# A change to a kernel

A Trainium2 kernel in raw Bass. Each change is traced through the code before it is run; then its result is given, and at the end why.

## The inputs

From the reference program:

~~~python
D_MODEL = 1024
BATCH = 1
SEQ = 1024
DEPTH = 1
CHUNK = 64
Q_BLOCK = 128
HEAD_DIM = D_MODEL // 16
NEG_INF = -1e30
H_A = 4
H_IDX = 4
D_IDX = HEAD_DIM // 2
TOPK_MAX = 256
H_B = 4
CONV_K = 4
H_C = 4
N_PREV_CHUNKS = 8
MAX_REL_PAST = 128
N_REL = CHUNK + MAX_REL_PAST
H_D = 4
DQ_D = HEAD_DIM // 2
W_A = H_A * HEAD_DIM
W_B = H_B * HEAD_DIM
W_C = H_C * HEAD_DIM
W_D = H_D * 2 * DQ_D
W_BRANCH = W_A
N_BRANCH = 4
COL_SIZES = (W_A, W_A, W_A, H_IDX * D_IDX, D_IDX, H_IDX,
             W_B, W_B, W_B, H_B, H_B, W_B,
             W_C, W_C, W_C,
             W_D, W_D, W_D)
C_IN = sum(COL_SIZES)
N_GROUPS = 4
EXPERTS_PER_GROUP = 8
N_EXPERTS = N_GROUPS * EXPERTS_PER_GROUP
TOP_K_INNER = 2
F_EXPERT = D_MODEL // 2
MOE_BLOCK = 128
kernel_name = 'hybrid_gated_dsa_mlstm_band_diffattn_hmoe'
_drawn_inputs = setup_inputs
def setup_inputs(seed: int = 0) -> dict:
    key = jax.random.key(seed)
    ks = jax.random.split(key, 24)
    f32 = jnp.float32
    nl = DEPTH
    def nrm(k, shape, scale):
        return jax.random.normal(k, shape, f32) * scale
    return {
        'x': nrm(ks[0], (BATCH, SEQ, D_MODEL), 1.0),
        'norm_mix_g': 1.0 + nrm(ks[1], (nl, D_MODEL), 0.01),
        'w_in': nrm(ks[2], (nl, D_MODEL, C_IN), D_MODEL ** -0.5),
        'conv_w': nrm(ks[3], (nl, CONV_K, 2 * W_B), CONV_K ** -0.5),
        'conv_b': nrm(ks[4], (nl, 2 * W_B), 0.01),
        'mlstm_i_bias': nrm(ks[5], (nl, H_B), 0.1),
        'mlstm_f_bias': jnp.linspace(3.0, 6.0, H_B, dtype=f32)[None, :] + nrm(ks[6], (nl, H_B), 0.1),
        'mlstm_norm_g': 1.0 + nrm(ks[7], (nl, W_B), 0.01),
        'relpos_bias': nrm(ks[8], (nl, H_C, N_REL), 0.1),
        'diff_lambda': nrm(ks[9], (nl, 4, DQ_D), 0.1),
        'diff_norm_g': 1.0 + nrm(ks[10], (nl, W_D), 0.01),
        'w_branch': nrm(ks[11], (nl, N_BRANCH, W_BRANCH, D_MODEL), W_BRANCH ** -0.5),
        'w_gate': nrm(ks[12], (nl, D_MODEL, N_BRANCH * D_MODEL), D_MODEL ** -0.5),
        'w_out': nrm(ks[13], (nl, D_MODEL, D_MODEL), (N_BRANCH * D_MODEL) ** -0.5),
        'norm_ffn_g': 1.0 + nrm(ks[14], (nl, D_MODEL), 0.01),
        'router_group_w': nrm(ks[15], (nl, D_MODEL, N_GROUPS), D_MODEL ** -0.5),
        'router_group_b': nrm(ks[16], (nl, N_GROUPS), 0.01),
        'router_expert_w': nrm(ks[17], (nl, D_MODEL, N_EXPERTS), D_MODEL ** -0.5),
        'router_expert_b': nrm(ks[18], (nl, N_EXPERTS), 0.01),
        'expert_w1': nrm(ks[19], (nl, N_EXPERTS, D_MODEL, F_EXPERT), D_MODEL ** -0.5),
        'expert_w3': nrm(ks[20], (nl, N_EXPERTS, D_MODEL, F_EXPERT), D_MODEL ** -0.5),
        'expert_w2': nrm(ks[21], (nl, N_EXPERTS, F_EXPERT, D_MODEL), F_EXPERT ** -0.5),
        'final_norm_g': 1.0 + nrm(ks[22], (D_MODEL,), 0.01),
    }
def setup_inputs(seed=0):
    import zlib
    import numpy as np
    out = dict(_drawn_inputs(seed))
    spreads = {}
    factors = {'norm_mix_g': 2.824,
     'conv_b': 27.349,
     'mlstm_i_bias': 64.0,
     'mlstm_norm_g': 45.869,
     'relpos_bias': 8.0,
     'diff_lambda': 4.0,
     'diff_norm_g': 27.688,
     'router_group_b': 31.801,
     'router_expert_b': 11.526,
     'final_norm_g': 31.862,
     'norm_ffn_g': 5.579}
    for name, (base, spread) in spreads.items():
        noise = np.random.default_rng([zlib.crc32(name.encode()), seed]).standard_normal(out[name].shape)
        drawn = base * np.exp(spread * noise) if base else spread * noise
        out[name] = jnp.asarray(drawn.astype(out[name].dtype))
    for name, factor in factors.items():
        out[name] = (out[name] * factor).astype(out[name].dtype)
    return out
~~~

## The kernel

This version passes the check below. Parts that the changes do not touch are left out, as marked.

~~~python
from contextlib import ExitStack
import concourse.bass as bass
from concourse import mybir
F32 = mybir.dt.float32
F32R = mybir.dt.float32r
I32 = mybir.dt.int32
U32 = mybir.dt.uint32
ALU = mybir.AluOpType
ACT = mybir.ActivationFunctionType
AX = mybir.AxisListType
P = 128
SEQ = 1024
DM = 1024
NT = SEQ // P
KC = DM // P
CH = 64
HD = 64
NH = 4
W = NH * HD
# ... lines 20 to 25 left out
BAND = 640
GW = W + 3 * NH
# ... lines 28 to 51 left out
    sem, count = chain
# ... lines 53 to 57 left out
def build(nc, a):
    ctx = ExitStack()
    with ctx:
        first = 16512
        ctx.enter_context(nc.sbuf_tensor("sbuf_room", [P, 207 * 256], F32))
        def sb(name, shape, at_kb, dt=F32):
            return nc.alloc_sbuf_tensor_at(name, shape, dt, offset=first + int(at_kb * KB))
        early = []
        def sem(name):
            return nc.alloc_semaphore(name=name)
        def early_sem(name):
            early.append(sem(name))
# ... lines 70 to 73 left out
        s.sb, s.sem, s.dram = sb, sem, dram
        s.dve_chain, s.act_chain, s.pool_chain = ((sem(n), [0]) for n in ("dve_chain", "act_chain", "pool_chain"))
        s.psum = ctx.enter_context(nc.psum_tensor("psum", [P, 8, 512], F32))
        s.ident = sb("ident", [P, P], 204)
        s.h_hi, s.h_lo = sb("h_hi", [P, KC, SEQ], 0, F32R), sb("h_lo", [P, KC, SEQ], 32, F32R)
        s.q1, s.k1, s.v1 = sb("q1", [P, 2, SEQ], 64), sb("k1", [P, 2, SEQ], 72), sb("v1", [P, NT, W], 80)
        s.vB = sb("vB", [P, NT, NH, HD + 1], 80)
        s.q2, s.k2, s.v2 = sb("q2", [P, 2, SEQ], 88.25), sb("k2", [P, 2, SEQ], 96.25), sb("v2", [P, NT, W], 104.25)
        s.oB = sb("oB", [P, NT, W], 112.25)
# ... lines 83 to 103 left out
        def split_high(act, i):
            act.wait_ge(s.w_in[i % 2], 16 * (i // 2 + 1))
            nc.scalar.activation(s.w_hi[i % 2][:, :, :], s.w[i % 2][:, :, :], ACT.Copy).then_inc(s.w_high_done, 1)
# ... lines 107 to 137 left out
        s.sem = early_sem
        project(nc, a, s)
        attend(nc, a, s)
        s.sem = late_sem = sem
# ... lines 142 to 160 left out
        s.wa = [[sb(f"wa{j}_{q}", [P, 2, 2, FE], (96, 0)[j] + 8 * q) for q in range(4)] for j in range(2)]
        s.wd = [[sb(f"wd{j}_{q}", [P, 2, DM], 128 + 16 * j + 8 * q) for q in range(2)] for j in range(2)]
        s.wa_in = [[sem(f"wa_in{j}_{q}") for q in range(4)] for j in range(2)]
        s.wa_lo = [[sb(f"wa_lo{j}_{q}", [P, 2, 2, FE], (96, 0)[j] + 8 * q, F32R) for q in range(4)] for j in range(2)]
# ... lines 165 to 169 left out
        s.wb_in = [[sem(f"wb_in{j}_{q}") for q in range(2)] for j in range(2)]
# ... lines 171 to 177 left out
        s.sem = fresh_sem
        mix(nc, a, s)
        routing = route(nc, a, s)
        s.sem = late_sem
        expert = experts(nc, a, s)
        combination = combine(nc, a, s)
        with nc.Block() as block:
            @block.sync
            def _(sp):
# ... lines 187 to 190 left out
            def _(pool):
# ... lines 192 to 195 left out
            def _(pe):
# ... lines 197 to 199 left out
            def _(act):
# ... lines 201 to 204 left out
            def _(dve):
# ... lines 206 to 209 left out
def project(nc, a, s):
    sb, sem, psum = s.sb, s.sem, s.psum
# ... lines 212 to 217 left out
    v_buf = [sb(f"v_buf{i}", [P, 2 * W], 187.25 + 2 * i) for i in range(2)]
# ... lines 219 to 231 left out
    kt = sb("kt", [P, NT, W], 147.25)
# ... lines 233 to 246 left out
    s.gainB, s.gainD = sb("gainB", [P, W], 197.25), sb("gainD", [P, W], 198.25)
# ... lines 248 to 283 left out
        kind, slot = (0, i - T_QC) if i < T_QA else (1, i - T_QA)
        return s.spill[kind, :, slot * SEQ:(slot + 1) * SEQ]
    with nc.Block() as block:
        @block.sync
        def _(sp):
# ... lines 289 to 319 left out
            for t in range(NT):
                sp.wait_ge(tok_taken, 2 * NT + t + 1)
                for kind in range(2):
                    at = 4 * SEQ + t * W
                    sp.dma_start(s.spill[1 - kind, :, at:at + W], v_buf[t % 2][:, kind * W:(kind + 1) * W]
# ... lines 325 to 339 left out
        def _(pool):
            pool.memset(eps[:, :], EPS).then_inc(eps_ready, 1)
            pool.memset(s.ident[:, :], 0.0).then_inc(ident_ready, 1)
            pool.wait_ge(ident_ready, 1)
            pool.affine_select(out=s.ident[:, :], in_=s.ident[:, :], compare_op=ALU.not_equal, fill=1.0,
# ... lines 345 to 369 left out
        def _(act):
            link = chained(act, s.act_chain)
            def h_out(t):
                for q in range(2):
                    act.wait_ge(xT_ready, 2 * t + q + 1)
                    nc.scalar.activation(s.h_hi[:, 4 * q:4 * q + 4, t * P:(t + 1) * P],
                                         psum[:, (2 * t + q) % 4, :].rearrange("p (c n) -> p c n", n=P),
                                         ACT.Copy).then_inc(h_high, 1)
            def tok_out(t):
                act.wait_ge(tok_ready, t + 1)
                nc.scalar.activation(s.g12[:, t, :], psum[:, 4 + t % 4, W:GW], ACT.Copy)
                nc.scalar.activation(s.oB[:, t, :], psum[:, 4 + t % 4, 0:W], ACT.Copy).then_inc(tok_taken, 1)
            act.wait_ge(eps_ready, 1)
            link(nc.scalar.activation(rstd[:, NT - 1:NT], eps[:, 0:1], ACT.Sqrt))
            for t in range(NT + 4):
# ... lines 385 to 393 left out
                if t == 1:
                    for q in range(2):
                        act.wait_ge(w12_in[q], 16)
                        nc.scalar.activation(w12_hi[:, 4 * q:4 * q + 4, :], w12[:, 4 * q:4 * q + 4, :],
                                             ACT.Copy).then_inc(w12_high, 1)
# ... lines 399 to 416 left out
            def v_high(c):
                act.wait_ge(wv_in, 16 * (c + 1))
                for q in range(4):
                    nc.scalar.activation(wv_hi[:, 2 * q:2 * q + 2, :], wv[:, 2 * q:2 * q + 2, :],
                                         ACT.Copy).then_inc(wv_high, 1)
            v_high(0)
            for n in range(4):
                s.after_tile(act, n // 2)
                nc.scalar.activation(idx_qk[:, n // 2, (n % 2) * 512:(n % 2 + 1) * 512], psum[:, n, :],
                                     ACT.Copy).then_inc(idx_proj_taken, 1)
            s.split_high(act, 2)
            n = 0
            for b in idx_blocks:
                for h in range(NH):
# ... lines 431 to 440 left out
                    if n % 3 == 2:
                        t = n // 3
                        act.wait_ge(tok_ready, NT + t + 1)
                        nc.scalar.activation(s.vB[:, t, :, 0:HD],
                                             psum[:, t % 4, 0:W].rearrange("p (h d) -> p h d", d=HD), ACT.Copy)
                        nc.scalar.activation(s.v2[:, t, :], psum[:, t % 4, W:2 * W], ACT.Copy).then_inc(tok_taken, 1)
                    n += 1
            act.wait_ge(gate_cols, 1)
            nc.scalar.activation(s.a_tok[:, :, :], psum[:, 4, 0:NT * NH].rearrange("p (t h) -> p t h", h=NH),
                                 ACT.Copy).then_inc(gate_cols_taken, 1)
# ... lines 451 to 453 left out
            def tile_out(i):
# ... lines 455 to 464 left out
                nc.scalar.activation(dst, psum[:, bank:bank + 2, :].rearrange("p a b -> p (a b)"),
                                     ACT.Copy).then_inc(proj_taken, 1)
# ... lines 467 to 471 left out
            def v_out(t):
# ... lines 473 to 475 left out
                nc.scalar.activation(v_buf[t % 2][:, :], psum[:, t % 4, :], ACT.Copy).then_inc(tok_taken, 1)
# ... lines 477 to 485 left out
            for n in range(NT // 2):
                act.wait_ge(prep_ready, n + 2)
                nc.scalar.activation(kt[:, 2 * n:2 * n + 2, :].rearrange("p t n -> p (t n)"),
                                     psum[:, n % 2, :], ACT.Copy).then_inc(prep_taken, 1)
# ... lines 490 to 504 left out
        def _(dve):
# ... lines 506 to 707 left out
        def _(pe):
# ... lines 709 to 720 left out
            def turn(t):
                pe.wait_ge(normed, t + 1)
                for q in range(2):
# ... lines 724 to 726 left out
                    for c in range(4):
                        ins = nc.tensor.transpose(psum[:, n % 4, c * P:(c + 1) * P],
                                                  xs[:, t, (4 * q + c) * P:(4 * q + c + 1) * P], s.ident[:, :])
# ... lines 730 to 741 left out
            for g in range(2):
                for t in range(NT):
                    ins = nc.tensor.transpose(psum[0:NH, 4 + 2 * g + t // 4, (t % 4) * P:(t % 4 + 1) * P],
                                              s.g12[:, t, NH * (g + 1):NH * (g + 2)], s.ident[:, :])
# ... lines 746 to 749 left out
            def b_ends():
# ... lines 751 to 754 left out
                for t in range(NT):
                    ins = nc.tensor.transpose(psum[:, 3, (NT + t) * NH:(NT + t + 1) * NH],
                                              s.negm[:, t * P:(t + 1) * P], s.ident[0:NH, 0:NH])
                ins.then_inc(prep_ready, 1)
            def b_keys(n):
# ... lines 760 to 763 left out
                for q in range(4):
                    b, c = 2 * n + q // 2, q % 2
                    ins = nc.tensor.transpose(psum[:, n % 2, q * P:(q + 1) * P],
                                              s.k1[:, c, b * P:(b + 1) * P], s.ident[:, :])
# ... lines 768 to 863 left out
            for g in range(2):
                for t in range(NT):
                    at = (g * NT + t) * NH
                    ins = nc.tensor.transpose(psum[:, 4, at:at + NH], rows[g][:, t * P:(t + 1) * P],
                                              s.ident[0:NH, 0:NH])
# ... lines 869 to 885 left out
def attend(nc, a, s):
    sb, sem, psum = s.sb, s.sem, s.psum
    pbuf = [sb(f"pbuf{i}", [P, SEQ], 139.25 + 4 * i) for i in range(4)]
    pt = [sb(f"pt{i}", [P, 512], 155.25 + 2 * i) for i in range(4)]
    sq = sb("sq", [P, NT * NH, HD], 163.25)
    bias = sb("bias", [P, NH, BAND], 112.25)
    mask01 = sb("mask01", [P, 3 * P], 202)
    zeros = sb("zeros", [CAP, DM], 191.25)
    gate_out = [sb(f"gate_out{i}", [P, 512], 187.25 + 2 * i) for i in range(2)]
    s.yT_again = yT_again = [sb("yT_again0", [P, 2, SEQ], 80), sb("yT_again1", [P, 2, SEQ], 72)]
    s.yA = sb("yA", [P, 2, SEQ], 112.25)
    out_of = {"C": s.q1, "A": s.yA}
    q_of = {"B": s.q1, "D": s.q2, "C": s.q1, "A": s.q2}
    k_of = {"B": s.k1, "D": s.k2, "C": s.k1, "A": s.k2}
    gainD, lam = s.gainD, s.lam
    stat = sb("stat", [P, 4, 8], 205.125)
    sums = sb("sums", [P, 2, NH, 2], 205.25)
    inv = sb("inv", [P, NH], 205.375)
    ms = sb("msD", [P, NT * NH], 205.625)
    eps = sb("eps2", [P, 1], 205.875)
    far_of = {"q": sb("q_far", [P, 2, 512], 163.25), "k": sb("k_far", [P, 2, 512], 167.25)}
    far_in = sem("far_in")
    bias_in = sem("bias_in")
    scores_ready, stats_ready, exp_done = sem("scores_ready"), sem("stats_ready"), sem("exp_done")
    diff_ready, pt_ready, pt_copied = sem("diff_ready"), sem("pt_ready"), sem("pt_copied")
    pv_done, out_normed = sem("pv_done"), sem("out_normed")
    squares_summed, roots, y_ready = sem("squares_summed"), sem("roots"), s.y_ready
    gain_ready, band_ready = s.gain_ready, sem("band_ready")
    aneg_ready, mask_ready = sem("aneg_ready"), sem("mask_ready")
    zeros_ready, zeros_stored, gate_taken = sem("zeros_ready"), sem("zeros_stored"), sem("gate_taken")
# ... lines 916 to 921 stand in the diff
    b_units = [(b, h) for b in range(NT) for h in range(NH)]
    units = [(kind, b, h) for kind in "DCA" for b, h in b_units]
    NU = len(units)
    def keys(kind, b):
        k0 = max(0, b - BAND // P + 1) if kind == "C" else 0
        return k0, b + 1 - k0
    def slots(u):
        return (0, 1) if units[u][0] == "D" else (u % 2,)
    def bufs(u):
        return (2 * (u % 2), 2 * (u % 2) + 1) if units[u][0] == "D" else (u % 4,)
    def before(u, of):
        mine = set(of(u))
        return max((v for v in range(u) if mine & set(of(v))), default=None)
    groups = []
    for u, (kind, b, h) in enumerate(units):
        together = 1 if kind == "D" else 2
        if u % together:
            continue
        k0, nk = keys(kind, b)
        for g0 in range(0, nk, 4):
            for r in range(together):
                groups.append((u + r, g0, min(4, nk - g0), g0 + 4 >= nk))
        if u % NB == Y_AT.get(kind):
            groups += [({"D": "B", "C": "D"}[kind], g, 4, False) for g in range(4)]
    ready_after = {g[0]: i + 1 for i, g in enumerate(groups)}
    pv_after, _m = {}, 0
    for g in groups:
        if not isinstance(g[0], str):
            _m += 1
            pv_after[g[0]] = _m
    copied_by = {g[0]: i + 1 for i, g in enumerate(groups) if isinstance(g[0], str)}
    BURST = 3 * KC
    def gates_before(u):
        return BURST * u if u <= NB else BURST * NB + BURST // 2 * (u - NB)
    burst_after = {u: gates_before(u + 1) // BURST - 1 for u in range(NU) if gates_before(u + 1) % BURST == 0}
    def unit_of(t):
        return 2 * t if t <= NB // 2 else NB + 4 * (t - NB // 2)
    high_at = {unit_of(t - 1) + (1 if t <= NB // 2 else 2): NTT + t for t in range(2, NGT)}
    low_at = {unit_of(t - 1) + (2 if t <= NB // 2 else 4): NTT + t for t in range(2, NGT)}
# ... lines 961 to 963 left out
    for kind, _, _ in units:
        n_exp.append(n_exp[-1] + (2 if kind == "D" else 1))
# ... lines 966 to 971 left out
    with nc.Block() as block:
        @block.sync
        def _(sp):
            def bring(kind, done):
# ... lines 976 to 979 left out
                dst = s.v1 if kind == "C" else s.v2
# ... lines 981 to 986 left out
            for k in range(2 * NGT):
# ... lines 988 to 1001 left out
                for n, at in ((0, 12), (1, 41)):
                    if k == at:
                        sp.wait_ge(pt_copied, copied_by["BD"[n]])
# ... lines 1005 to 1008 left out
                if k == 54:
                    sp.wait_ge(out_normed, 2 * NT)
# ... lines 1011 to 1021 left out
        def _(pool):
# ... lines 1023 to 1033 left out
        def _(act):
            link = chained(act, s.act_chain)
            def gate_store(k):
# ... lines 1037 to 1039 left out
                nc.scalar.activation(gate_out[k % 2][:, :], psum[:, 7, :], ACT.Copy).then_inc(gate_taken, 1)
            at, m = [0], [0]
            def copy_group():
                what, g0, ng, last = groups[at[0]]
                act.wait_ge(pt_ready, at[0] + 1)
                src = psum[:, 4 + at[0] % 2, 0:ng * P]
                if isinstance(what, str):
                    c, t0 = g0 % 2, g0 // 2 * 4
                    dst = k_of[what][:, c, t0 * P:(t0 + 4) * P]
                else:
                    dst = pt[m[0] % 4][:, 0:ng * P]
                    if m[0] >= 4:
                        act.wait_ge(pv_done, m[0] - 3)
                    m[0] += 1
                nc.scalar.activation(dst, src, ACT.Copy).then_inc(pt_copied, 1)
                at[0] += 1
            def copy_strings():
                while at[0] < len(groups) and isinstance(groups[at[0]][0], str):
                    copy_group()
            def exp(u):
                kind, b, h = units[u]
                wd = keys(kind, b)[1] * P
                act.wait_ge(stats_ready, n_exp[u] + 1)
                buf = pbuf[bufs(u)[0]][:, 0:wd]
                nc.scalar.activation(buf, buf, ACT.Exp, bias=stat[:, u % 4, 0:1], scale=-1.0,
                                     accum_out=sums[:, b % 2, h, 0:1]).then_inc(exp_done, 1)
            def scale(u):
                wd = keys(*units[u][0:2])[1] * P
                buf = pbuf[bufs(u)[0]][:, 0:wd]
                act.wait_ge(inv_ready, u - NB + 1)
                nc.scalar.activation(buf, buf, ACT.Copy, scale=stat[:, u % 4, 6:7]).then_inc(scaled, 1)
            for u in range(NB + 1):
                if u < NB:
                    kind, b, h = units[u]
                    wd = keys(kind, b)[1] * P
                    prev = before(u, bufs)
                    if prev is not None:
                        act.wait_ge(pt_ready, ready_after[prev])
                    if h == 0 and u // NH >= 2:
                        act.wait_ge(out_normed, u // NH - 1)
                    act.wait_ge(stats_ready, n_exp[u] + 1)
                def diff_exp(r):
                    nc.scalar.activation(pbuf[bufs(u)[r]][:, 0:wd], slot_cols(r, wd), ACT.Exp,
                                         bias=stat[:, u % 4, 2 + r:3 + r], scale=DI ** -0.5,
                                         accum_out=sums[:, b % 2, h, r:r + 1]).then_inc(exp_done, 1)
                if u < NB:
                    diff_exp(0)
                while u and (isinstance(groups[at[0]][0], str) or groups[at[0]][0] < u):
                    copy_group()
                if u < NB:
                    act.wait_ge(stats_ready, n_exp[u] + 2)
# ... lines 1091 to 1096 stand in the diff
                exp(u)
            for u in (NB, NB + 1):
                scale(u)
            for u in range(NB, NU, 2):
                if u == NB + 6:
                    act.wait_ge(squares_summed, 1)
                    act.wait_ge(aneg_ready, 1)
                    nc.scalar.activation(ms[:, :], ms[:, :], ACT.Sqrt, bias=eps[:, 0:1],
                                         scale=1.0 / HD).then_inc(roots, 1)
                copy_group()
                copy_group()
                if u + 2 < NU:
                    exp(u + 2)
                    exp(u + 3)
                if keys(*units[u][0:2])[1] > 4:
                    copy_group()
                    copy_group()
                if u + 2 < NU:
                    scale(u + 2)
                    scale(u + 3)
                gate_store(burst_after[u + 1])
                copy_strings()
                for v in (u + 2, u + 3):
                    if v in high_at:
                        s.split_high(act, high_at[v])
                if u == NU - 4:
                    act.wait_ge(mix_in, 64)
                    nc.scalar.activation(s.wb_hi[0][:, :, :, :], s.wb[0][:, :, :, :], ACT.Copy).then_inc(wb_split, 1)
        @block.vector
        def _(dve):
# ... lines 1127 to 1133 stand in the diff
                                          ).then_inc(out_normed, 1)
# ... lines 1135 to 1143 stand in the diff
                dve.wait_ge(exp_done, 2 * v + 2)
                link(nc.vector.reciprocal(stat[:, v % 4, 4:5], sums[:, b % 2, h, 1:2]))
                link(nc.vector.scalar_tensor_tensor(out=stat[:, v % 4, 5:6], in0=stat[:, v % 4, 4:5],
                                                    scalar=sums[:, b % 2, h, 0:1], in1=lam[:, 4:5],
                                                    op0=ALU.mult, op1=ALU.mult))
                p0, p1 = (pbuf[k][:, 0:wd] for k in bufs(v))
                nc.vector.scalar_tensor_tensor(out=p0, in0=p1, scalar=stat[:, v % 4, 5:6], in1=p0,
                                               op0=ALU.mult, op1=ALU.add).then_inc(diff_ready, 1)
            def maxima(u):
                _, b, h = units[u]
                wd = width(b)
                for r in range(2):
                    dve.wait_ge(scores_ready, 2 * u + r + 1)
                    link(nc.vector.memset(psum[0:CH, 2 * r + (wd - CH) // 512, (wd - CH) % 512:
                                               (wd - CH) % 512 + CH], NEG))
                    link(nc.vector.reduce_max(stat[:, u % 4, r:r + 1], slot_cols(r, wd), AX.X))
                    nc.vector.tensor_scalar(stat[:, u % 4, 2 + r:3 + r], stat[:, u % 4, r:r + 1],
                                            -DI ** -0.5, None, ALU.mult).then_inc(stats_ready, 1)
            def masked(u):
                kind, b, h = units[u]
                wd = keys(kind, b)[1] * P
                dve.wait_ge(scores_ready, NB + u + 1)
                dve.wait_ge(pt_ready, ready_after[before(u, bufs)])
                if kind == "C":
                    dve.wait_ge(band_ready, 1)
                    add = bias[:, h, BAND - wd:BAND]
                elif b < 2:
                    dve.wait_ge(mask_ready, 1)
                    add = mask01[:, b * P:b * P + wd]
# ... lines 1173 to 1179 left out
            def inverse(u):
                _, b, h = units[u]
                dve.wait_ge(exp_done, n_exp[u + 1])
                nc.vector.reciprocal(stat[:, u % 4, 6:7], sums[:, b % 2, h, 0:1]).then_inc(inv_ready, 1)
            def more(u):
                heads = q_of["D"][:, :, :].rearrange("p c (n d) -> p (c n) d", d=HD)
                h = u % NH
                if u == NB + 2:
                    link(nc.vector.tensor_tensor(sq[:, :, :], heads, heads, ALU.mult))
                elif u == NB + 3:
                    nc.vector.tensor_reduce(out=ms[:, :], in_=sq[:, :, :], axis=AX.X, op=ALU.add
                                            ).then_inc(squares_summed, 1)
                elif u == NB + 8:
                    dve.wait_ge(roots, 1)
                    link(nc.vector.reciprocal(ms[:, :], ms[:, :]))
                    link(nc.vector.tensor_tensor(heads, heads, ms[:, :].unsqueeze(2).to_broadcast([P, NT * NH, HD]),
                                                 ALU.mult))
                elif u == NB + 9:
                    yy = q_of["D"][:, :, :].rearrange("p c (t n) -> p c t n", n=P)
                    nc.vector.tensor_tensor(yy, yy, gainD[:, :].rearrange("p (c n) -> p c n", c=2).unsqueeze(2)
                                            .to_broadcast([P, 2, NT, P]), ALU.mult).then_inc(y_ready, 1)
                else:
                    s.select(link, early_selects.get(u, 3) if u < NB else 2 if u < 2 * NB or h == 0 else 1)
            for u in range(NB):
                if u:
                    differ(u - 1)
                maxima(u)
                if u in low_at:
                    s.split_low(dve, low_at[u])
                more(u)
                if u in norm_at:
                    norm(norm_at[u])
            differ(NB - 1)
            for u in range(NB, NU, 2):
                masked(u)
                masked(u + 1)
                inverse(u)
                inverse(u + 1)
                if u in norm_at:
                    norm(norm_at[u])
                for v in (u, u + 1):
                    if v in low_at:
                        s.split_low(dve, low_at[v])
                for v in (u, u + 1):
                    more(v)
            dve.wait_ge(wb_split, 1)
            nc.vector.tensor_tensor(s.wb_lo[0][:, :, :, :], s.wb[0][:, :, :, :],
                                    s.wb_hi[0][:, :, :, :].bitcast(F32), ALU.subtract)
            norm(3 * NT - 1)
        @block.tensor
        def _(pe):
            def head(x, h, t0, n):
                r = HD * (h % 2)
                return x[r:r + HD, h // 2, t0 * P:(t0 + n) * P]
            def score(first, count):
                kind, b, h = units[first]
                k0, nk = keys(kind, b)
                if kind == "D" and (b, h) == (4, 0):
                    pe.wait_ge(far_in, 64)
                if first == NB:
                    pe.wait_ge(c_in, 48)
                if first == 2 * NB:
                    pe.wait_ge(a_in, 48)
                places = [(u, r, slot) for u in range(first, first + count) for r, slot in enumerate(slots(u))]
                for c0 in range(0, nk * P, 512):
                    c1 = min(nk * P, c0 + 512)
                    for u, r, slot in places:
                        h, prev = units[u][2], before(u, slots)
                        if c0 == 0 and prev is not None:
                            if units[prev][0] == "D":
                                pe.wait_ge(exp_done, n_exp[prev] + (r + 1 if kind == "D" else 2))
                            else:
                                pe.wait_ge(stats_ready, n_exp[prev + 1])
                        q, k, q0 = q_of[kind], k_of[kind], 0
                        if kind == "D":
                            row, rows = DI * (2 * (h % 2) + r), DI
                            if c0:
                                q, k, q0, row = far_of["q"], far_of["k"], 512, (row + HD) % P
                        else:
                            row, rows = HD * (h % 2), HD
                        ins = nc.tensor.matmul(psum[:, 2 * slot + c0 // 512, 0:c1 - c0],
                                               q[row:row + rows, h // 2, b * P - q0:(b + 1) * P - q0],
                                               k[row:row + rows, h // 2, k0 * P + c0 - q0:k0 * P + c1 - q0],
# ... lines 1263 to 1294 stand in the diff
                    half, k, r = g // BURST % 2, n // 3, n % 3
                    if g % (2 * BURST) == 0:
                        pe.wait_ge(s.w_low_done, NTT + t + 1)
                    if n == 0 and g:
                        pe.wait_ge(gate_taken, g // BURST)
                    w, x = ((s.w_hi[t % 2], s.h_hi), (s.w_hi[t % 2], s.h_lo), (s.w_lo[t % 2], s.h_hi))[r]
                    ins = nc.tensor.matmul(psum[:, 7, :], w[:, k, :], x[:, k, half * 512:(half + 1) * 512],
                                           start=(n == 0), stop=(n == BURST - 1))
                    if n == BURST - 1:
                        ins.then_inc(s.gate_ready, 1)
            score(0, 1)
            gate(0, BURST // 2)
            waiting, weighed = [], [0]
            def weigh_waiting():
# ... lines 1309 to 1315 stand in the diff
                    ins = nc.tensor.transpose(psum[:, 4 + i % 2, j * P:(j + 1) * P],
                                              pbuf[bufs(what)[0]][:, (g0 + j) * P:(g0 + j + 1) * P], s.ident[:, :])
                ins.then_inc(pt_ready, 1)
            def pair(i):
                u = groups[i][0]
                part = BURST // 3
# ... lines 1322 to 1327 stand in the diff
                    turn(i + r)
                weigh_waiting()
                gate(gates_before(u) + part, part)
                if not groups[i][3]:
                    for r in range(2):
                        pe.wait_ge(pt_copied, i + 2 + r - 1)
                        turn(i + 2 + r)
                    waiting.append(i)
                    weigh_waiting()
                    i += 2
                waiting.append(i)
                gate(gates_before(u) + 2 * part, part)
            for i, (what, g0, ng, last) in enumerate(groups):
                if isinstance(what, str):
                    weigh_waiting()
                    pe.wait_ge(pt_copied, i - 1)
                    if g0 == 0:
                        pe.wait_ge(y_ready, "BD".index(what) + 1)
                    c, t0 = g0 % 2, g0 // 2 * 4
                    for t in range(4):
                        ins = nc.tensor.transpose(psum[:, 4 + i % 2, t * P:(t + 1) * P],
                                                  q_of[what][:, c, (t0 + t) * P:(t0 + t + 1) * P], s.ident[:, :])
                    ins.then_inc(pt_ready, 1)
                    continue
                kind, b, h = units[what]
                if kind != "D":
                    if g0 == 0 and h % 2 == 0:
                        pair(i)
# ... lines 1356 to 1378 stand in the diff
    sb, sem, psum = s.sb, s.sem, s.psum
    order = "BDCA"
    raw = {"A": s.yA, "B": s.yT_again[0], "C": s.q1, "D": s.yT_again[1]}
    y_hi = {n: sb("y_hi" + n, [P, 2, SEQ], 8 * i, F32R) for i, n in enumerate(order)}
    y_lo = {n: sb("y_lo" + n, [P, 2, SEQ], 32 + 8 * i, F32R) for i, n in enumerate(order)}
    wb = s.wb
    wb_lo, wb_hi = s.wb_lo, s.wb_hi
    NG_IN = 5
    gate = [sb(f"gate{i}", [P, SEQ], (160, 164, 168, 176, 180)[i]) for i in range(NG_IN)]
    prod = [sb(f"prod{i}", [P, SEQ], 184 + 4 * i) for i in range(2)]
    mixT = sb("mixT", [P, NT, KC, P], 96)
    s.mix_lo = mix_lo = sb("mix_lo", [P, NT, KC, P], 96, F32R)
    s.mix_hi = mix_hi = sb("mix_hi", [P, NT, KC, P], 128, F32R)
    w_out = sb("w_out", [P, KC, DM], 64)
    s.w_out_lo, s.w_out_hi = sb("w_out_lo", [P, KC, DM], 64, F32R), sb("w_out_hi", [P, KC, DM], 0, F32R)
    w_high, w_low, w_out_in = sem("wo_high"), sem("wo_low"), sem("w_out_in")
    halves = [(h, k) for h in range(2) for k in range(0, KC, 2)]
    gate_in = [sem(f"gate_in{i}") for i in range(NG_IN)]
    wb_in = [sem(f"wbr_in{i}") for i in range(2)]
    y_high, y_low, wb_high, wb_low = sem("y_high"), sem("y_low"), sem("wb_high"), sem("wb_low")
    up_ready, sig_ready, up_used = sem("up_ready"), sem("sig_ready3"), sem("up_used")
    mixed, mix_high, mix_low = (sem(n) for n in ("mixed", "mix_high", "mix_low"))
    def out_part(t, h, k):
        cols = slice(h * 512, (h + 1) * 512)
        for i, (x, w) in enumerate(((mix_hi, s.w_out_hi), (mix_hi, s.w_out_lo), (mix_lo, s.w_out_hi))):
            ins = nc.tensor.matmul(psum[:, 2 * (t % 2) + h, :], x[:, t, k, :], w[:, k, cols],
                                   start=(k == 0 and i == 0), stop=(k == KC - 1 and i == 2))
        return ins
    s.out_part = out_part
    pieces = [(n, k, h) for n in order for h in range(2) for k in range(2)]
    steps = [(d, m) for d in range(KC) for m in range(4)]
    with nc.Block() as block:
        @block.sync
        def _(sp):
            def load_gate(c):
                d, m = steps[c]
                sp.dma_start(gate[c % NG_IN][:, :], s.gate_pre[d * 4 + "ABCD".index(order[m])]
# ... lines 1416 to 1436 left out
        def _(pe):
# ... lines 1438 to 1453 left out
            for n, (h, k0) in enumerate(halves):
                pe.wait_ge(w_low, n + 1)
                for t in range(2):
                    if n == 0:
                        pe.wait_ge(up_used, 4 * KC - 3 + t)
                    for k in range(k0, min(k0 + 2, KC - 1)):
# ... lines 1460 to 1463 left out
        def _(act):
            def high_b(d):
                if d >= 2:
                    act.wait_ge(wb_in[d % 2], 16 * (d // 2))
                nc.scalar.activation(wb_hi[d % 2][:, :, :, :], wb[d % 2][:, :, :, :], ACT.Copy).then_inc(wb_high, 1)
            def high_mix(d):
                act.wait_ge(mixed, d + 1)
                nc.scalar.activation(mix_hi[:, :, d, :], mixT[:, :, d, :], ACT.Copy).then_inc(mix_high, 1)
            def high_w(n):
# ... lines 1473 to 1475 left out
                nc.scalar.activation(s.w_out_hi[:, k:k + 2, cols], w_out[:, k:k + 2, cols], ACT.Copy).then_inc(w_high, 1)
            for n, k, h in pieces:
                cols = slice(h * 512, (h + 1) * 512)
                nc.scalar.activation(y_hi[n][:, k, cols], raw[n][:, k, cols], ACT.Copy).then_inc(y_high, 1)
            high_b(1)
            for c, (d, m) in enumerate(steps):
# ... lines 1482 to 1491 left out
                nc.scalar.activation(gate[c % NG_IN][:, :], gate[c % NG_IN][:, :], ACT.Sigmoid).then_inc(sig_ready, 1)
# ... lines 1493 to 1497 left out
        def _(dve):
# ... lines 1499 to 1519 left out
            for c, (d, m) in enumerate(steps):
# ... lines 1521 to 1528 left out
                nc.vector.tensor_tensor(prod[m > 0][:, :], up, gate[c % NG_IN][:, :], ALU.mult).then_inc(up_used, 1)
# ... lines 1530 to 1547 left out
def route(nc, a, s):
    sb, sem, psum = s.sb, s.sem, s.psum
# ... lines 1550 to 1637 left out
    def scalar(act):
# ... lines 1639 to 1642 left out
        def turned(t):
            for h in range(2):
# ... lines 1645 to 1647 left out
                nc.scalar.activation(xT[t % 2][:, 4 * h:4 * h + 4, :].rearrange("p c n -> p (c n)"),
                                     psum[:, 4 + h, :], ACT.Copy).then_inc(xT_taken, 1)
# ... lines 1650 to 1666 left out
        nc.scalar.activation(s.w_ring[0][:, :], s.wa[0][0][:, :, :, :].rearrange("p c m n -> p (c m n)"),
                             ACT.Copy).then_inc(s.a_high, 1)
    def vector(dve):
        link = chained(dve, s.dve_chain)
        def add(t, h):
# ... lines 1672 to 1674 left out
            half = s.x2[t][:, h * 512:(h + 1) * 512]
            nc.vector.tensor_tensor(half, psum[:, 2 * (t % 2) + h, :], half, ALU.add).then_inc(x2_ready, 1)
# ... lines 1677 to 1803 left out
    def tensor(pe):
# ... lines 1805 to 1816 left out
        def turn(t, h):
# ... lines 1818 to 1820 left out
            for c in range(4):
                k = 4 * h + c
                ins = nc.tensor.transpose(psum[:, 4 + h, c * P:(c + 1) * P],
                                          s.x2[t][:, k * P:(k + 1) * P], s.ident[:, :])
# ... lines 1825 to 1842 left out
        for t in range(2, NT):
            last = t - 1 if t > 2 else 0
# ... lines 1845 to 1853 left out
            for h in range(2):
                turn(last, h)
            project_out(t, 1, (0, 1))
            turned_logits(last)
# ... lines 1858 to 1882 left out
def experts(nc, a, s):
    sb, sem, psum = s.sb, s.sem, s.psum
    wa, wb = s.wa, s.wd
    wa_lo, w_hi, xg, xg_in = s.wa_lo, s.w_ring, s.xg, s.xg_in
    wb_lo = [[sb(f"wb_lo{j}_{q}", [P, 2, DM], 128 + 16 * j + 8 * q, F32R) for q in range(2)] for j in range(2)]
# ... lines 1888 to 1913 left out
    ov = {n: sem("ov_" + n) for n in ("go", "idx", "rows", "weights", "xT", "xT_taken", "up", "glu", "half",
# ... lines 1915 to 1927 left out
    def x_transposes(j):
        for c in range(KC):
            ins = nc.tensor.transpose(psum[:, c // 4, (c % 4) * CAP:(c % 4 + 1) * CAP],
                                      xg[j][:, c * P:(c + 1) * P], s.ident[0:CAP, 0:CAP])
        return ins
    def h_transposes():
        for f in range(FT):
            ins = nc.tensor.transpose(psum[:, 2, f * CAP:(f + 1) * CAP], hid[:, f * P:(f + 1) * P],
                                      s.ident[0:CAP, 0:CAP])
# ... lines 1937 to 1958 left out
    def overflow(eng, body, before=None):
# ... lines 1960 to 1995 left out
    def gpsimd(pool):
# ... lines 1997 to 2000 left out
        def body(i, j, start, last):
# ... lines 2002 to 2024 left out
    def tensor(pe):
# ... lines 2026 to 2066 left out
        def body(i, j, start, last):
# ... lines 2068 to 2076 left out
            if not last:
# ... lines 2078 to 2081 left out
            if not start:
                down(i if j else i - 1, 1 - j, isinstance(i, int) and i * 2 + j == 1, range(1 if last else 2))
# ... lines 2084 to 2086 left out
            if last:
# ... lines 2088 to 2118 left out
    def scalar(act):
        def high_a(i, j, q, used=None, first=False):
# ... lines 2121 to 2124 left out
            nc.scalar.activation(hi_a(j, q, first).rearrange("p c m n -> p (c m n)"),
                                 wa[j][q][:, :, :, :].rearrange("p c m n -> p (c m n)"),
                                 ACT.Copy).then_inc(a_high, 1)
        def high_b(i, j, q, used, end=False):
# ... lines 2129 to 2132 left out
            nc.scalar.activation(dst.rearrange("p f n -> p (f n)"),
                                 wb[j][q][:, :, :].rearrange("p f n -> p (f n)"), ACT.Copy).then_inc(b_high, 1)
        def x_high(i, j, first):
# ... lines 2136 to 2138 left out
            nc.scalar.activation(x_flat(xT_hi[j]), x_banks(), ACT.Copy).then_inc(xT_high, 1)
        def y_end(i):
            act.wait_ge(y_stored[1], i * 16)
            for h in range(2):
                act.wait_ge(b_used, i * 4 + 3 + h)
                half = slice(h * 512, (h + 1) * 512)
                nc.scalar.activation(yo[1][:, half], y_banks(True)[:, h, :], ACT.Copy).then_inc(y_half, 1)
                act.wait_ge(y_half, h + 1)
                act.dma_start(s.ys[(i * 2 + 1) * CAP:(i * 2 + 2) * CAP, half], yo[1][:, half]).then_inc(y_stored[1], 16)
        def y_out(i, j, first):
# ... lines 2149 to 2151 left out
            nc.scalar.activation(yo[j][:, :], y_banks().rearrange("p a b -> p (a b)"),
                                 ACT.Copy).then_inc(y_taken, 1)
            act.wait_ge(y_taken, i * 2 + (j + 1))
            act.dma_start(s.ys[bass.ds((i * 2 + j) * CAP, CAP), :], yo[j][:, :]).then_inc(y_stored[j], 16)
        def body(i, j, start, last):
# ... lines 2157 to 2172 left out
            if not last:
# ... lines 2174 to 2176 left out
            if not (start or last):
                y_out(i if j else i - 1, 1 - j, early)
            act.wait_ge(hT_ready, i * 2 + (j + 1))
            if not (start or last):
                act.wait_ge(b_used, i * 4 + 2 * j)
            nc.scalar.activation(h_flat(hT_of[last][0]), h_bank(), ACT.Copy).then_inc(hT_high, 1)
            if last:
# ... lines 2184 to 2198 left out
        def body(b):
            act.wait_ge(ov["xT"], b + 1)
            nc.scalar.activation(x_flat(xT_ov), x_banks(), ACT.Copy).then_inc(ov["xT_taken"], 1)
# ... lines 2202 to 2204 left out
            nc.scalar.activation(h_flat(hT_ov), h_bank(), ACT.Copy).then_inc(ov["hT_taken"], 1)
            act.wait_ge(ov["y"], b + 1)
            nc.scalar.activation(yo[0][:, :], y_banks().rearrange("p a b -> p (a b)"),
                                 ACT.Copy).then_inc(ov["y_taken"], 1)
# ... lines 2209 to 2211 left out
    def vector(dve):
        def glu(half, value, at=UP):
            nc.vector.tensor_tensor(act_[:, :], psum[0:CAP, at, :], act_[:, :], ALU.mult).then_inc(half, 1)
            dve.wait_ge(half, value)
# ... lines 2216 to 2258 left out
        def body(i, j, start, last):
# ... lines 2260 to 2275 left out
            if not last:
                for q in range(1, 4):
                    low_a(ni, nj, q)
            t_hi, t_lo = hT_of[last]
            if last:
# ... lines 2281 to 2284 left out
            if last:
# ... lines 2286 to 2329 left out
        def body(b):
            dve.wait_ge(ov["glu"], b + 1)
            glu(ov["half"], b + 1).then_inc(ov["hid"], 1)
# ... lines 2333 to 2335 left out
    sb, sem = s.sb, s.sem
# ... lines 2337 to 2445 left out
~~~

## The check

Each version is built for the chip and then run in the instruction-level simulator with its race detector on. The run must end, and the outputs must be finite and agree with the reference within bounds. A version can fail by a data race, a semaphore race, a deadlock, NaN or inf, wrong values, a read of memory that it has not written, or a refusal by the build. The simulator fills memory that was never written with NaN and refuses most reads of bytes that still belong to an earlier tile.

## Change 1, to the kernel above

~~~diff
--- before.py
+++ after.py
@@ -916,6 +916,8 @@
     gate_stored = [sem(f"gate_stored{i}") for i in range(2)]
     yT_stored, c_in, a_in = sem("yT_stored"), sem("c_in"), sem("a_in")
     mix_in, wb_split = sem("mix_in"), sem("wb_split")
+    outT = sb("outT", [P, W], 196)
+    outT_copied, back_ready = sem("outT_copied"), sem("back_ready")
     NB = NT * NH
     Y_AT = {"D": 10, "C": 16}
     scaled, inv_ready = sem("scaled"), sem("inv_ready")
@@ -1091,6 +1093,9 @@
                     diff_exp(1)
                 if u and u - 1 in burst_after:
                     gate_store(burst_after[u - 1])
+                if u and u % NH == 0:
+                    act.wait_ge(pv_done, pv_after[u - 1])
+                    nc.scalar.activation(outT[:, :], psum[:, 6, 0:W], ACT.Copy).then_inc(outT_copied, 1)
                 if u in high_at:
                     s.split_high(act, high_at[u])
             for u in (NB, NB + 1):
@@ -1127,7 +1132,10 @@
             link = chained(dve, s.dve_chain)
             def norm(n):
                 kind, b = units[n * NH][0:2]
-                dve.wait_ge(pv_done, pv_after[n * NH + NH - 1])
+                if kind == "D":
+                    dve.wait_ge(back_ready, n + 1)
+                else:
+                    dve.wait_ge(pv_done, pv_after[n * NH + NH - 1])
                 if kind != "D":
                     nc.vector.tensor_copy(out_of[kind][:, :, b * P:(b + 1) * P],
                                           psum[:, 6, 0:2 * P].rearrange("p (c n) -> p c n", c=2)
@@ -1135,9 +1143,9 @@
                     return
                 link(nc.vector.reciprocal(inv[:, :], sums[:, b % 2, :, 0]))
                 nc.vector.tensor_tensor(token_heads(kind, b),
-                                        psum[:, 6, 0:W].rearrange("p (c h d) -> p c h d", c=2, d=HD),
+                                        psum[:, 6, W:2 * W].rearrange("p (c h d) -> p c h d", c=2, d=HD),
                                         by_head(inv[:, :]), ALU.mult).then_inc(out_normed, 1)
-            norm_at = {NH * n + (4 if n < NT else 6): n for n in range(NU // NH)}
+            norm_at = {NH * n + (5 if n < NT - 1 else 4 if n < NT else 6): n for n in range(NU // NH)}
             def differ(v):
                 _, b, h = units[v]
                 wd = width(b)
@@ -1263,32 +1271,42 @@
                                                start=True, stop=True)
                         if c1 == nk * P:
                             ins.then_inc(scores_ready, 1)
-            values = {"D": s.v2, "C": s.v1, "A": s.v2}
+            values = {"C": s.v1, "A": s.v2}
             def weigh(i, m):
                 u, g0, ng, last = groups[i]
                 kind, b, h = units[u]
                 k0, nk = keys(kind, b)
                 n = u // NH
-                if kind != "D":
-                    pe.wait_ge(pt_copied, i + 2)
-                    if h == 0 and g0 == 0:
-                        pe.wait_ge(out_normed, n)
-                    for j in range(ng):
-                        for r in range(2):
-                            ins = nc.tensor.matmul(psum[HD * r:HD * r + HD, 6, h // 2 * P:(h // 2 + 1) * P],
-                                                   values[kind][:, k0 + g0 + j, (h + r) * HD:(h + r + 1) * HD],
-                                                   pt[(m + r) % 4][:, j * P:(j + 1) * P],
-                                                   start=(g0 + j == 0), stop=(g0 + j == nk - 1))
-                    ins.then_inc(pv_done, 2)
-                    return
-                pe.wait_ge(pt_copied, i + 1)
-                if h == 0 and g0 == 0 and n:
+                pe.wait_ge(pt_copied, i + 2)
+                if h == 0 and g0 == 0:
                     pe.wait_ge(out_normed, n)
                 for j in range(ng):
-                    ins = nc.tensor.matmul(psum[:, 6, h * HD:(h + 1) * HD], pt[m % 4][:, j * P:(j + 1) * P],
-                                           values[kind][:, k0 + g0 + j, h * HD:(h + 1) * HD],
-                                           start=(g0 + j == 0), stop=(g0 + j == nk - 1))
-                ins.then_inc(pv_done, 1)
+                    for r in range(2):
+                        ins = nc.tensor.matmul(psum[HD * r:HD * r + HD, 6, h // 2 * P:(h // 2 + 1) * P],
+                                               values[kind][:, k0 + g0 + j, (h + r) * HD:(h + r + 1) * HD],
+                                               pt[(m + r) % 4][:, j * P:(j + 1) * P],
+                                               start=(g0 + j == 0), stop=(g0 + j == nk - 1))
+                ins.then_inc(pv_done, 2)
+            def weigh_two(i, m):
+                _, b, h = units[groups[i][0]]
+                parts = (b + 4) // 4
+                pe.wait_ge(pt_copied, i + 1)
+                if h == 1 and b:
+                    pe.wait_ge(out_normed, b)
+                for j in range(b + 1):
+                    for r in range(2):
+                        ins = nc.tensor.matmul(psum[HD * r:HD * r + HD, 6, h // 2 * P:(h // 2 + 1) * P],
+                                               s.v2[:, j, (h - 1 + r) * HD:(h + r) * HD],
+                                               pt[(m + r * parts + j // 4) % 4][:, j % 4 * P:(j % 4 + 1) * P],
+                                               start=(j == 0), stop=(j == b))
+                ins.then_inc(pv_done, 2 * parts)
+                return 2 * parts
+            def turn_back(b):
+                pe.wait_ge(outT_copied, b + 1)
+                for c in range(2):
+                    ins = nc.tensor.transpose(psum[:, 6, W + c * P:W + (c + 1) * P], outT[:, c * P:(c + 1) * P],
+                                              s.ident[:, :])
+                ins.then_inc(back_ready, 1)
             def gate(first, count):
                 for g in range(first, first + count):
                     t, n = g // (2 * BURST), g % BURST
@@ -1309,7 +1327,7 @@
                 while waiting:
                     i = waiting.pop()
                     weigh(i, weighed[0])
-                    weighed[0] += 1 if units[groups[i][0]][0] == "D" else 2
+                    weighed[0] += 2
             def turn(i):
                 what, g0, ng, last = groups[i]
                 for j in range(ng):
@@ -1322,6 +1340,8 @@
                 if u + 2 < NU:
                     score(u + 2, 2)
                 gate(gates_before(u), part)
+                if u == NB:
+                    turn_back(NT - 1)
                 for r in range(2):
                     pe.wait_ge(pt_copied, i + r - 1)
                     pe.wait_ge(scaled, u + r - NB + 1)
@@ -1356,23 +1376,22 @@
                     continue
                 if i >= 2:
                     pe.wait_ge(pt_copied, i - 1)
-                quarter = BURST // 4
+                half = BURST // 2
                 if g0 == 0:
                     if what + 1 < NB:
                         score(what + 1, 1)
                     else:
                         score(NB, 2)
                     if what:
-                        gate(gates_before(what), 2 * quarter)
+                        gate(gates_before(what), half)
+                    if what and h == 0:
+                        turn_back(b - 1)
                     pe.wait_ge(diff_ready, what + 1)
                 turn(i)
                 if last:
-                    gate(gates_before(what) + 2 * quarter, quarter)
-                weigh_waiting()
-                waiting.append(i)
-                if last:
-                    gate(gates_before(what) + 3 * quarter, quarter)
-                    weigh_waiting()
+                    gate(gates_before(what) + half, half)
+                    if h % 2:
+                        weighed[0] += weigh_two(i, weighed[0])
             weigh_waiting()
             pe.wait_ge(pt_copied, len(groups))
 def mix(nc, a, s):
~~~

### Trace

1. The hunks in order.
- Hunk 1: adds `outT`, [128, 256] F32 at 196 KB, and semaphores `outT_copied`, `back_ready`.
- Hunk 2: ACT, at every `u % NH == 0` with u ≥ 4, waits on `pv_done` and copies bank 6 columns 0:256 to `outT`.
- Hunk 3: a D `norm` waits on `back_ready`.
- Hunk 4: it reads bank 6 columns 256:512, and `norm_at` for blocks 0 to 6 moves from 4n+4 to 4n+5.
- Hunk 5: D weighing leaves `weigh` for `weigh_two`; `turn_back` is added.
- Hunk 6: `weighed` always steps by 2 in `weigh_waiting`.
- Hunk 7: `pair` calls `turn_back(7)` at u = 32.
- Hunk 8: the D loop takes gates in halves, turns back at h = 0, and weighs at odd h.

2. Does `outT` overlap something? It takes 1 KB, 196 to 197. `zeros` ends at 191.25 + 4 = 195.25, `gate_out` at 191.25, `gainB` starts at 197.25 and `mask01` at 202. No printed attend buffer meets it. Allocations in lines 83 to 103 are left out and cannot be excluded. ACT writes all 128 partitions and 256 columns before PE reads them.

3. Operands of `weigh_two`. The stationary operand is `s.v2[:, j, 64 columns]`, the moving one is `pt` [128 keys, 128 queries], and the output is 64 partitions by 128 columns. For h = 1, heads 0 and 1 go to rows 0–63 and 64–127, columns 0:128; for h = 3, heads 2 and 3 go to columns 128:256. After the transpose, column c*128 + 64r + d holds head 2c+r, which is how "p (c h d)" reads it. The values and order match `by_head`. The transposes are F32 into F32 PSUM with a full identity.

4. Do the start flags destroy anything? The two interleaved groups of `weigh_two` lie in quadrants 0–1 and 2–3. The Trainium skill's PSUM page says that a starting matmul clears bits, not data, per bank and quadrant, so different quadrants are independent. Columns 0:128 are finished before h = 3 starts columns 128:256, and `turn_back` runs only after h = 3. No group is open in the quadrants whose bits are cleared. Closed by program order on PE.

5. Counts. `parts = (b + 4) // 4` gives 1 for b = 0..3 and 2 for b = 4..7, equal to ceil((b+1)/4), the groups per D unit.
- Block 0: the h = 1 weigh raises `pv_done` to 2, h = 3 to 4; `pv_after[3]` = 4.
- Block 4: starts at 16; h = 1 gives 20, h = 3 gives 24; `pv_after[19]` = 24.
- Block 7: ends at 48; `pv_after[31]` = 48.
`weighed` starts C at 48, matching ACT's `m`.

6. Can the `pt` ring of four hang, since two heads are now held? With parts 2, a pair holds m0..m0+3, exactly four. The copy of m0+3 waits `pv_done` ≥ m0, which the previous pair delivered. The index is `m + r*parts + j//4`: at b = 4, j = 4, r = 1 it is m+3, columns 0:128, correct. Reuse of slot m0 waits `pv_done` ≥ m0-3; as values jump from m0-4 to m0-2 or m0, passing means that the earlier pair that held this slot finished. The string groups after unit 10 do not advance m; they do advance i, and `pt_copied, i + 1` for unit 11 counts them. Closed.

7. Bank 6 between engines. Sequence around block b:
- PE `weigh_two` h = 3 increments `pv_done`; ACT waits for the block's full count and reads columns 0:256.
- PE `turn_back(b)` waits `outT_copied` ≥ b+1, then writes columns 256:512.
- DVE waits `back_ready` ≥ b+1 and reads them.
- PE's next bank 6 write, h = 1 of block b+1, has `pe.wait_ge(out_normed, b)` with its own b, meaning norm of the preceding block is done.
- After block 7, the first C `weigh` waits `out_normed` ≥ 8.
PE, ACT and DVE never touch the bank together. `outT` rewritten by ACT for b+1 waits on `pv_done` from matmuls issued after `turn_back(b)`; the TensorE page says that matmuls complete in program order, so that read has ended.

8. Does ACT's new wait at u = 4 make a cycle?
- ACT in iteration 4: `diff_exp(0)`, copies of unit 3, `diff_exp(1)`, `gate_store(3)`, then `pv_done` ≥ 4.
- PE in unit 3: `score(4,1)`, gates, `diff_ready` ≥ 4, turn, second gate half, `weigh_two`. This needs the unit 3 copies, already issued by ACT, and `differ(3)`, in DVE iteration 4 before its maxima.
- PE in unit 4: `score(5,1)` needs the exponentials of unit 4, issued before the ACT wait; the gates need `gate_taken` ≥ 4, given by `gate_store(3)`; `turn_back(0)` then needs `outT_copied` ≥ 1.
- DVE in iteration 5: `differ(4)`, `maxima(5)` (scores from PE unit 4), then `norm(0)` needing `back_ready` ≥ 1, issued before PE waits `diff_ready` ≥ 5.
- PE in unit 5: `weigh_two` needs `out_normed` ≥ 1, from that norm, which stands before `differ(5)` in iteration 6.
No cycle. Left at 4n+4, norm would come before `differ(4)`; that still would not wait on `diff_ready`, since `turn_back` precedes that wait.

9. The splits. `high_at` for t ≤ 16 is 2t-1, odd, so it never follows the new ACT wait in its iteration. `low_at` is 2t; at u = 8, DVE iteration 8 holds no norm, and PE's gates of unit 8 precede `turn_back(1)`. PE in unit 8 waits for that low split.

10. The last block.
- ACT iteration 32 copies unit 31, stores gate 31, waits `pv_done` ≥ 48 and copies `outT`.
- PE in `pair` at u = 32: `score(34, 2)` needs `stats_ready` from `masked(32)` and `masked(33)`.
- DVE does both first, then `inverse`, which needs ACT `exp(32)` and `exp(33)`, issued after the `outT` copy with no need of `norm(7)`.
- Then `norm(7)` waits `back_ready` ≥ 8; `turn_back(7)` follows gates that need `gate_taken` ≥ 32, already given. `scaled` comes after `inv_ready`. This closes.

11. Is `sums` overwritten before the later norm? `norm(n)` reads `sums[n % 2]` at DVE iteration 4n+5. ACT writes that half again at block n+2 after `out_normed` ≥ n+1. For block 7, half 1 is next written by `exp(36)`, which needs `masked(36)`, later on DVE than `norm(7)`. The removed `pv_done` wait is covered: `differ` waited `exp_done` for every unit of the block. `token_heads` is defined in left out lines; if it is the block's columns of `q2`, all scores of that block were done already.

12. Gates: unit 0 takes 12 up front and 12 after its turn; the others 12 + 12 = 24 = `BURST`. `n == 0` falls only on the first half. The hidden `select` waits and `bring` are unprinted.

13. Nothing printed fails. The riskiest new access is the DVE read of bank 6 columns 256:512 beside PE's next weighing; `pe.wait_ge(out_normed, b)` closes it. The remaining doubt is an unseen buffer at 196 KB or an unseen wait. The forecast is a pass.

Verdict before the run: it passes the check (chance of passing: 86 in 100).

### Result

The version deadlocked.

~~~text
DeadlockException: Deadlock detected!
simulate(): machine quiescent with 12 timeline(s) still parked — deadlock:
  Core 0: PE waits for DVE, DVE waits for PE.
  The program has branches, so an instruction said to be still to come may never run.
  Core 0: PE is stuck at I-7709 (EventSemaphore, just before kernel.py:1319): w_low_done (Sem106) is 34 and must be >= 35. DVE I-5690 (TensorTensor, kernel.py:109) would add 1, but comes 2 instructions after I-5686, where DVE is stuck; 15 more instructions would add to it.
  Core 0: DVE is stuck at I-5686 (Reciprocal, kernel.py:1144): back_ready (Sem205) is 7 and must be >= 8. PE I-7720 (Matmult, kernel.py:1307) would add 1, but comes 10 instructions after I-7709, where PE is stuck.
  Core 0: SP is stuck at I-3584 (DMACopy, kernel.py:994): gate_taken (Sem196) is 32 and must be >= 33. ACT I-4184 (Activation, 
~~~

## Trying a fix

PE waits for `w_low_done` ≥ 35 and has 34; DVE waits in `norm(7)` for `back_ready` ≥ 8 and has 7. The SP line, which is cut, only follows from this. In `pair` at u = 32, `gates_before(32)` is 768, so `gate` has t = 16 and needs `NTT + 17` low splits. The split comes from `low_at[32]`, since `unit_of(15) + 2` is 32. On DVE, `norm_at` places `norm(7)` at the same u, before `split_low`. Change 1 made that norm wait for `turn_back(NT - 1)`, which it placed behind the gate. Either order can be turned; moving the transpose before the gate leaves the DVE order alone. In the D loop the split precedes any norm, and C and A norms do not use `back_ready`.

~~~diff
--- before.py
+++ after.py
@@ -1340,7 +1340,7 @@
                 if u + 2 < NU:
                     score(u + 2, 2)
-                gate(gates_before(u), part)
                 if u == NB:
                     turn_back(NT - 1)
+                gate(gates_before(u), part)
                 for r in range(2):
                     pe.wait_ge(pt_copied, i + r - 1)
~~~

`turn_back(7)` needs only the `outT` copy, which ACT reaches after `pv_done` 48 and `gate_store(31)`, both fed by PE work of unit 31. Then `norm(7)` runs, `split_low` follows and the gate goes on. No count, buffer or bank changes. The remaining risk is a fault hidden behind the deadlock, such as an unprinted buffer at 196 KB or a left-out wait in `bring`; a pass is expected. Chance of passing: 86 in 100.

The patched version passed the check.

The run confirms that `turn_back(NT - 1)` ahead of the gates ends the deadlock, and that nothing behind it fails the check; the patched version was not run on a chip. The patch cures the fault. Calling `split_low` before `norm` on DVE would be another place.

## Why change 1 failed

The deciding rule comes from the code: each engine reaches its waits in written order, and here each needed the other's later increment. Before the change, `norm(7)` waited on `pv_done`. PE's `weigh_waiting()` had completed that count in unit 31, before these gates, so the norm could stand ahead of the split. A chip would likely hang too (not run), since the Trainium skill's page "Debugging Trainium Hangs" names unsatisfiable semaphore waits as a cause.

The trace in hindsight. Step 10 went wrong. It says that `turn_back(7)` "follows gates that need `gate_taken` ≥ 32, already given", and so checks only one of the two waits inside `gate`. The other, `pe.wait_ge(s.w_low_done, NTT + t + 1)`, also falls due there.

Step 9 had the means to see it. It derived `low_at` as 2t for t ≤ 16 but tried only u = 8, in the D loop, where `split_low` stands before `norm`. The endpoint t = 16 falls in the second DVE loop, where the order is the reverse.

Step 10's "This closes" and the pass in step 13 fall with it. The counts in steps 5, 6 and 12 hold. The trace named no second fault, and the patched version showed none.

To carry over. When a consumer's wait is moved to a later increment of another engine, list every wait which that engine meets before the increment, and check that none needs work queued behind the consumer. Do this at the boundary trip too, where a schedule table crosses from one loop into another with a different statement order.
